# A change to a kernel

A Trainium2 kernel in raw Bass. Each change is traced through the code before it is run; then its result is given, and at the end why.

## The inputs

From the reference program:

~~~python
D_MODEL = 1024
BATCH = 1
SEQ = 256
DEPTH = 2
D_FF = 2816
GDN_HEADS = 8
GDN_DK = 128
GDN_DV = 128
GDN_CONV = 4
CHUNK = 64
CNV_CH = 1024
CNV_K = 31
W_Q = GDN_HEADS * GDN_DK
W_K = GDN_HEADS * GDN_DK
W_V = GDN_HEADS * GDN_DV
W_Z = GDN_HEADS * GDN_DV
W_BETA = GDN_HEADS
W_A = GDN_HEADS
W_GLU = 2 * CNV_CH
W_GATE = 2 * D_MODEL
SPLITS = [int(s) for s in np.cumsum([W_Q + W_K + W_V, W_Z, W_BETA, W_A, W_GLU])]
P_IN = W_Q + W_K + W_V + W_Z + W_BETA + W_A + W_GLU + W_GATE
RMS_EPS = 1e-6
LN_EPS = 1e-5
DEPTH_2 = 4
N_MIXERS = 3
N_GLA = (DEPTH_2 + 2) // 3
N_MLA = (DEPTH_2 + 1) // 3
N_CONV = DEPTH_2 // 3
ALPHA = (2 * DEPTH_2) ** 0.25
BETA = (8 * DEPTH_2) ** -0.25
PLE_DIM = 256
D_FF_2 = 4 * D_MODEL
MAX_OFFSET = 4096
GLA_HEADS = 4
GLA_DK = D_MODEL // 2 // GLA_HEADS
GLA_DV = D_MODEL // GLA_HEADS
GLA_GATE_RANK = 16
GLA_TAU = 16.0
GLA_HK = GLA_HEADS * GLA_DK
GLA_HV = GLA_HEADS * GLA_DV
GLA_IN = 2 * GLA_HK + GLA_HV + D_MODEL + GLA_GATE_RANK
MLA_V = 128
def setup_inputs(seed=0):
    out = dict(first_inputs(seed))
    for name, value in second_inputs(seed + 1).items():
        if name != "x":
            out[name + "_2"] = value
    return out
def setup_inputs(seed=0):
    import zlib
    import numpy as np
    out = dict(_drawn_inputs(seed))
    spreads = {}
    factors = {'ffn1_norm_pre': 3.005,
     'ffn1_norm_post': 4.3,
     'mix_norm_post': 3.378,
     'gdn_norm_w': 4.89,
     'cnv_pw1_b': 4.12,
     'cnv_ln_g': 4.02,
     'cnv_ln_b': 4.433,
     'cnv_b_o': 2.833,
     'ffn2_norm_pre': 5.16,
     'ffn2_norm_post': 7.564,
     'gla_b_gate_2': 8.0,
     'gla_norm_g_2': 8.0,
     'mla_q_norm_2': 8.0,
     'mla_kv_norm_2': 8.0}
    for name, (base, spread) in spreads.items():
        noise = np.random.default_rng([zlib.crc32(name.encode()), seed]).standard_normal(out[name].shape)
        drawn = base * np.exp(spread * noise) if base else spread * noise
        out[name] = __import__('jax').numpy.asarray(drawn.astype(out[name].dtype))
    for name, factor in factors.items():
        out[name] = (out[name] * factor).astype(out[name].dtype)
    return out
~~~

## The kernel

This version passes the check below. Parts that the changes do not touch are left out, as marked.

~~~python
from contextlib import ExitStack
import numpy as np
import concourse.bass as bass
from concourse import mybir
F32 = mybir.dt.float32
F32R = mybir.dt.float32r
I32 = mybir.dt.int32
ALU = mybir.AluOpType
ACT = mybir.ActivationFunctionType
AX = mybir.AxisListType
P = 128
D = 1024
SEQ = 256
NT = SEQ // P
KC = D // P
UW = 1024
# ... lines 17 to 23 stand in the diff
FF1_N = FF1 // 256
FF2_N = 4 * D // BANK
GH, GDK = 8, 128
CH = 64
CONV1 = 4
CONVB = 31
LH, LDV = 4, 256
MH, MN, MR = 8, 128, 64
RMS_EPS, LN_EPS, L2_EPS = 1e-6, 1e-5, 1e-6
ALPHA = (2 * L2) ** 0.25
TAU = 16.0
KINDS = ["gla", "mla", "conv", "gla"]
LEVELS = [1, 2, 4, 8, 16, 32]
NORM_SCALE = float(GDK) ** -0.5
MLA_SCALE = float(MN + MR) ** -0.5
class Columns:
    def __init__(self):
        self.at, self.n, self.parts = {}, 0, []
    def add(self, name, key, count):
        self.at[key] = self.n
        self.parts.append((name, key, count))
        self.n += count
def column_layout():
    c = Columns()
    for i in range(L1):
        c.add("ffn1_norm_pre", ("ffn1", i), KC)
        c.add("mix_norm_pre", ("mix", i), KC)
        c.add("ffn2_norm_pre", ("ffn2", i), KC)
        c.add("gdn_conv_w", ("convw", i), 24 * CONV1)
        c.add("cnv_pw1_b", ("pw1b", i), 16)
        c.add("cnv_dw_w", ("dww", i), KC * CONVB)
        c.add("cnv_dw_b", ("dwb", i), KC)
        c.add("cnv_ln_g", ("lng", i), KC)
        c.add("cnv_ln_b", ("lnb", i), KC)
    c.add("conv_w_2", ("conv3", 0), KC * 3)
    return c
def row_layout():
    rows = []
    for i in range(L1):
        rows.append([("ffn1_norm_post", i)])
        rows.append([("cnv_b_o", i)])
        rows.append([("mix_norm_post", i)])
        rows.append([("ffn2_norm_post", i)])
    for i in range(L2):
        rows.append([("ln_g_2", i, 0), ("ln_b_2", i, 0)])
        rows.append([("ln_g_2", i, 1), ("ln_b_2", i, 1)])
    return rows
def unit_list():
    u = []
    def feature(w, i, col, k=KC, chunks=1):
        u.append(("T", w, i, col, k, chunks))
    def rows(w, i, kc, col=0, width=UW):
        u.append(("R", w, i, kc, col, width))
    def hidden(w, i, left, right):
        for k in range(0, KC, 2):
            u.append(("G", w, i, k, left, right))
    def ffn1(a, b, i):
        for c in range(FF1_N + 1):
            if c < FF1_N:
                hidden(a, i, c * 256, FF1 + c * 256)
            if c:
                for k in range(2):
                    rows(b, i, (c - 1) * 2 + k)
    for i in range(L1):
        ffn1("ffn1_w_in", "ffn1_w_out", i)
        for k in range(KC):
            rows("mix_w_in", i, k, 3072)
        for c in range(KC):
            feature("mix_w_in", i, 4112 + c * P)
            feature("mix_w_in", i, 4112 + 1024 + c * P)
        rows("mix_w_in", i, 0, 4096, 16)
        for c in range(24):
            feature("mix_w_in", i, c * P)
        for col in (4112 + 2048, 4112 + 2048 + BANK, 4112 + 3072, 4112 + 3072 + BANK):
            for k in range(0, KC, 2):
                rows("mix_w_in", i, k, col, BANK)
        for w in ("gdn_w_o", "cnv_w_o", "mix_w_out"):
            for k in range(KC):
                rows(w, i, k)
        ffn1("ffn2_w_in", "ffn2_w_out", i)
# ... lines 104 to 157 left out
    slot, before, turn, after = [], [], [], []
# ... lines 159 to 187 left out
            then = f"mix.{i}" if part == "ffn1" else f"ffn1.{i + 1}" if i + 1 < L1 else f"{KINDS[0]}.0"
            if part == "mix":
                s += [("z", tag), ("glu", tag, i), ("project16", tag), ("qkv", tag, i), ("mixer", tag, i),
                      ("turn", tag + ".y", None), ("gdn_out", tag, i, r), ("project", tag + ".cnv", 4, None),
                      ("blend", tag),
                      ("turn", tag + ".o", None), ("project", tag + ".out", 4, f"ffn2.{i}"),
                      ("post", tag, r + 1, 1.0, f"ffn2.{i}")]
                r += 2
            else:
                s += [("ffn", tag, FF1_N, 2, then), ("post", tag, r, 0.5, then)]
                r += 1
            prev = tag
    for i, kind in enumerate(KINDS):
        tag, mlp, ple = f"{kind}.{i}", f"mlp.{i}", f"ple.{i}"
        then = f"{KINDS[i + 1]}.{i + 1}" if i + 1 < L2 else None
        s += [("begin", tag, prev, None), (kind, tag, i // 3), ("project", tag + ".out", 4, mlp), ("ln", tag, r, mlp),
              ("begin", mlp, tag, None), ("ffn", mlp, FF2_N, 4, None), ("ln", mlp, r + 1, ple),
              ("ple_product", ple), ("begin", ple, mlp, None), ("project", ple + ".g", 0, then), ("ple", ple, i, then)]
        prev, r = ple, r + 2
    return s
GROUP = 4
GROUPS = GH // GROUP
GROUP_STEPS = 12 + 2 * (len(LEVELS) - 1)
PAIR_STEPS = GROUPS * GROUP_STEPS
MAIN_STEPS = NT * PAIR_STEPS
SIDE_STEPS = 2 * 2 * 5 + 2
_LEVELS = (len(LEVELS) - 1) * 2 * GROUPS
SIDE_FIRST = 2
SIDE_AT = [0, 1, 0, 1, 0, 1, 0, 1, 0, 1, 0, 0] + [0] * _LEVELS + [1, 0, 1, 0, 1, 0, 1, 0, 0, 1, 0, 0]
SIDE_AT_END = SIDE_AT[:-12] + [1, 0, 1, 0, 0, 1, 0, 0, 0, 1, 0, 1]
SIDE_STEPS_AT = SIDE_AT * (NT - 1) + SIDE_AT_END
TAPS_AT = [0, 0, 0, 0, 2, 2, 2, 2, 0, 0, 2, 2] + [0, 1, 1, 1] * (len(LEVELS) - 1) + [2, 2, 2, 2, 1, 1, 2, 2, 1, 1, 1, 1]
def pairs(group):
    for t in range(NT):
        both = [group(t, g) for g in range(GROUPS)]
        for _ in range(GROUP_STEPS):
            for one in both:
                next(one)
                yield
        for one in both:
            for _ in one:
                assert False
def interleave(main, side):
    taken = SIDE_FIRST
    for _ in range(SIDE_FIRST):
        next(side)
    for n, _ in enumerate(main):
        if SIDE_STEPS_AT[n]:
            next(side)
            taken += 1
    assert n + 1 == MAIN_STEPS and taken == SIDE_STEPS
    for _ in side:
        assert False
class Signals:
    def __init__(self, nc, ctx, plan):
        self.nc, self.ctx, self.plan = nc, ctx, plan
        self.sems, self.count, self.at = {}, {}, {}
    def sem(self, name):
        if name not in self.sems:
            self.sems[name] = self.ctx.enter_context(self.nc.semaphore(name))
            self.count[name] = 0
        return self.sems[name]
    def up(self, name, *keys, by=1):
        sem = self.sem(name)
        self.count[name] += by
        for key in keys:
            self.at[name, key] = self.count[name]
        return sem, by
    def reached(self, name, key):
        return self.sem(name), self.plan[name, key] if self.plan else 1
def emit(nc, io, plan, last=None):
    UNITS = unit_list()
    STAGES = stage_list()[:last]
    NU = plan["units"] if plan else len(UNITS)
    SLOT, BEFORE, TURN, AFTER = slot_table(UNITS)
    NARROW = narrow_units(UNITS)
    COLS, ROWS = column_layout(), row_layout()
    ctx = ExitStack()
    with ctx:
        sg = Signals(nc, ctx, plan)
# ... lines 268 to 273 stand in the diff
        x = sb("x_res", [P, NT, D])
        xn = sb("xn", [P, NT, D])
        h_hi = sb("h_hi_part", [P, KC, SEQ], F32R)
# ... lines 277 to 285 stand in the diff
        hid_lo = sb("hid_lo_part", [P, 2, 4, SEQ], F32R, ff)
        act_out = sb("act_out", [P, 2, NT, BANK], F32, ff)
        hid = sb("hid", [P, 2, NT, BANK], F32, ff)
        ple_g = sb("ple_g", [P, NT, D], F32, ff)
        ple_y = sb("ple_y", [P, NT, D], F32, ff)
        ple_p = sb("ple_p", [P, 2, SEQ], F32, ff)
        ple_hi = sb("ple_hi_part", [P, 2, SEQ], F32R, ff)
        ple_lo = sb("ple_lo_part", [P, 2, SEQ], F32R, ff)
        ff.close()
        m1 = ExitStack()
        zs = sb("zs", [P, NT, D], F32, m1)
        ga = sb("ga", [P, NT, D], F32, m1)
# ... lines 298 to 307 stand in the diff
        cacc = sb("conv_acc", [P, 2, SEQ], F32, mp)
        mp.close()
        rhs1 = sb("gdn_rhs1", [P, GROUP, 2 * GDK], F32, mw)
        mw.close()
        sig = cacc
        c_hi = sb("conv_hi_part", [P, KC, SEQ], F32R, m1)
        c_lo = sb("conv_lo_part", [P, KC, SEQ], F32R, m1)
        sb("glu_end", [P, 256], F32, m1)
        hc = sb("hc", [P, KC, SEQ], F32, m1)
        hsq = xn[:, :, :].rearrange("p t (c s) -> p (t c) s", s=SEQ)
        W0 = [sb(f"gdn_w{n}", [P, GROUP, GDK], F32, m1) for n in range(8)]
        W1 = [a.rearrange("p (h k) -> p h k", k=GDK) for b in (xn[:, 0, :], xn[:, 1, :], row[:, 0, 1, :], row[:, 1, 1, :])
              for a in (b[:, 0:BANK], b[:, BANK:])]
        GW = [[w[:, :, :] for w in W0], W1]
        rhs0 = sb("gdn_rhs", [P, GROUP, 2 * GDK], F32, m1)
        GRHS = [rhs0, rhs1]
        qkvT = sb("qkvT", [P, 24, SEQ], F32, m1)
        m1.close()
        m2 = ExitStack()
        lqT = sb("lqT", [P, LH, SEQ], F32, m2)
        lkT = sb("lkT", [P, LH, SEQ], F32, m2)
        lv = sb("lv", [P, NT, D], F32, m2)
        lr = sb("lr", [P, NT, D], F32, m2)
        lgw = ExitStack()
        lgT = sb("lgT", [17, SEQ], F32, lgw)
        wgu = sb("wgu", [17, 512], F32, lgw)
        lgw.close()
        lkd = sb("lkd", [P, NT, LH, P], F32, m2)
        la = sb("la", [P, NT, 512], F32, m2)
        lb_ = sb("lb", [P, NT, 512], F32, m2)
        lb_h = lb_[:, :, :].rearrange("p t (a s) -> p (t a) s", s=SEQ)
        LT = sb("LT", [P, LH, SEQ], F32, m2)
        ld = sb("ld", [P, LH, SEQ], F32, m2)
        lqe = sb("lqe", [P, LH, SEQ], F32, m2)
        lke = sb("lke", [P, LH, SEQ], F32, m2)
        lsc = sb("lsc", [P, NT, LH, P], F32, m2)
        lst = sb("lst", [P, LH, LDV], F32, m2)
        lend = sb("lend", [P, LH, 4], F32, m2)
        def tokens_last(ap):
            return ap.rearrange("p t (a s) -> p (t a) s", s=SEQ)
        xn_h = xn[:, :, :].rearrange("p t (a s) -> p t a s", s=SEQ)
        LQ, LK = [lqe[:, :, :], xn_h[:, 0]], [lke[:, :, :], xn_h[:, 1]]
        S = [lst[:, :, :], ld[:, :, :], tokens_last(la[:, :, :])]
        def level_of(n):
            return (n + 1) % 2
        gln = sb("gla_norm", [P, 1, LDV], F32, m2)
        m2.close()
        m3 = ExitStack()
        mw3 = ExitStack()
        mcn = sb("mcn", [P, NT, 512], F32, mw3)
        angle = sb("mla_angle", [P, SEQ], F32, mw3)
        posi = sb("posi", [P, SEQ], I32, mw3)
        turns = sb("mla_turns", [P, 2, SEQ], F32, mw3)
        red = sb("mla_reduced", [P, 2, SEQ], F32, mw3)
        mkr = sb("mkr", [P, SEQ], F32, mw3)
        mw3.close()
        msc = [sb("msc0", [P, MH, P], F32, m3), sb("msc1", [P, MH, SEQ], F32, m3)]
        mc3 = ExitStack()
        mc_hi = sb("mc_hi_part", [P, 4, SEQ], F32R, mc3)
        mc_lo = sb("mc_lo_part", [P, 4, SEQ], F32R, mc3)
        mqs = sb("mqs", [P, 4, SEQ], F32, mc3)
        mc3.close()
        mpT = [sb("mpT0", [P, MH, 1, P], F32, m3), sb("mpT1", [P, MH, NT, P], F32, m3)]
        mkrT = sb("mkrT", [P, SEQ], F32, m3)
        mqnT = sb("mqnT", [P, MH, SEQ], F32, m3)
        mknT = sb("mknT", [P, MH, SEQ], F32, m3)
        mqrT = sb("mqrT", [P, 4, SEQ], F32, m3)
        mv = sb("mv", [P, NT, D], F32, m3)
        rope = sb("rope", [P, 2, SEQ], F32, m3)
        mnorm = sb("mla_norm", [P, 1, 512], F32, m3)
        invf = sb("invf", [P, 1], F32, m3)
        mrow = sb("mla_masked", [1, P + CH], F32, m3)
        mst = sb("mst", [P, 4, NT, MH], F32, m3)
        HEADS = [[[0, 2, 4, 6], [1, 3, 5, 7]], [[0, 2], [1, 3], [4, 6], [5, 7]]]
        SCORE_BANK = [[2, 3], [6, 7, 4, 5]]
# ... lines 383 to 388 stand in the diff
        m4.close()
        wx = ExitStack()
        sb("below", [P, (W_TOP - 3 * 3 * UW * 4 - W_BASE) // 4], F32, wx)
        wx_raw = sb("wx_raw", [P, NS - NS_IN, UW], F32, wx)
        wx_hi = sb("wx_hi_part", [P, NS - NS_IN, UW], F32R, wx)
        wx_lo = sb("wx_lo_part", [P, NS - NS_IN, UW], F32R, wx)
        wx.close()
        def raw_of(s):
            return w_raw[:, s, :] if s < NS_IN else wx_raw[:, s - NS_IN, :]
        def hi_of(s):
            return w_hi[:, s, :] if s < NS_IN else wx_hi[:, s - NS_IN, :]
        def lo_of(s):
            return w_lo[:, s, :] if s < NS_IN else wx_lo[:, s - NS_IN, :]
        def unit_norm(u):
            kind, w, i, k = UNITS[u][:4]
            return [col((w[:4], i), k), col((w[:4], i), k + 1)] if kind == "G" and w.startswith("ffn") else None
        ps = ctx.enter_context(nc.psum_tensor("ps", [P, 8, BANK], F32))
        def acc(bank, t):
            return ps[:, bank + 2 * t:bank + 2 * t + 2, :].rearrange("p a b -> p (a b)")
        def heads_in(bank):
            return ps[:, bank, :].rearrange("p (h k) -> p h k", k=P)
        def pair(bank):
            return ps[:, bank:bank + 2, :].rearrange("p a (b c) -> p (a b) c", c=P)
        w_in = [sg.sem(f"w_in{n}") for n in range(NS)]
        PREV = {tag: (prev, key) for name, tag, prev, key in (x for x in STAGES if x[0] == "begin")}
        def turned_bank(t, b):
            return ps[:, 4 + 2 * t + b, :].rearrange("p (c s) -> p c s", s=P)
        def y_bank(tag, t, b):
            n = 2 * t + b if tag.startswith("gla") else 2 * (1 - t) + b
            return ps[:, n, :].rearrange("p (c s) -> p c s", s=P)
        def hid_bank(c, b):
            return ps[:, 2 * (c % 2) + b, :].rearrange("p (c s) -> p c s", s=SEQ)
        def col(key, n):
            at = COLS.at[key] + n
            return cols[:, at:at + 1]
        def wide(ap, n):
            return ap.rearrange("p (a b) -> p a b", b=1).to_broadcast([P, ap.shape[1], n])
        def slot_of(h):
            return (h % 2) * (MH // 2) + h // 2
        def over(ap, n):
            return ap.rearrange("p (a b) -> p a b", a=1).to_broadcast([P, n, ap.shape[1]])
        block = ctx.enter_context(nc.Block())
        @block.sync
        def _(sp):
            def unit_in(u):
                s = SLOT[u]
                if BEFORE[u] is not None:
                    sp.wait_ge(sg.sem("w_lo"), BEFORE[u] + 1)
                    if s >= NS_IN and any(NARROW[BEFORE[u]:u]):
                        mix = f"mix.{sum(NARROW[n] and not NARROW[n + 1] for n in range(u)) - 1}"
                        sp.wait_ge(*when("y", (mix + ".y", NT - 1)))
                sp.dma_start(raw_of(s), io["weights"][u]).then_inc(w_in[s], 16)
            sp.dma_start(x[:, 0, :], io["x"][:, 0]).then_inc(sg.sem("x_in0"), 16)
            sp.dma_start(const[:, C_ID, :], io["const"][:, C_ID]).then_inc(sg.sem("ident_in"), 16)
            sp.dma_start(cols[:, 0:KC], io["cols"][:, 0:KC]).then_inc(sg.sem("norm_in"), 16)
            unit_in(0)
            unit_in(1)
            sp.dma_start(x[:, 1, :], io["x"][:, 1]).then_inc(sg.sem("x_in1"), 16)
            unit_in(2)
            unit_in(3)
            sp.dma_start(cols[:, KC:], io["cols"][:, KC:]).then_inc(sg.sem("cols_in"), 16)
            for u in range(4, NS):
                unit_in(u)
            sp.dma_start(const[:, C_ID + 1:, :], io["const"][:, C_ID + 1:]).then_inc(sg.sem("const_in"), 16)
            for u in range(NS, NU):
                unit_in(u)
            for t in range(NT):
                sp.wait_ge(*when("x_new", ("end", t)))
                sp.dma_start(io["out"][:, t], x[:, t, :]).then_inc(sg.sem("stored"), 16)
            sp.wait_ge(sg.sem("stored"), 16 * NT)
        @block.tensor
        def _(pe):
            used = [0]
            def mm(out, lhsT, rhs_, start=True, stop=True):
                return nc.tensor.matmul(out, lhsT, rhs_, start=start, stop=stop, skip_group_check=True)
            def next_unit():
                u = used[0]
                used[0] += 1
                pe.wait_ge(sg.sem("w_lo"), u + 1)
                return SLOT[u]
# ... lines 469 to 779 left out
            def conv_spread(tag, n, bank):
                pe.wait_ge(*(when("ln_mean_out", tag) if n == 0 else when("root", tag + ".c")))
                for t in range(NT):
                    last_ = mm(ps[:, bank, t * P:(t + 1) * P],
                               lnm[:, 2 * n + t:2 * n + t + 1].to_broadcast([P, P]), ident)
# ... lines 785 to 1651 left out
        def _(dve):
# ... lines 1653 to 1944 left out
            def side(tag):
# ... lines 1946 to 1955 left out
                V.tensor_copy(lnm[:, 0:2], ps[:, 6, 0:2]).then_inc(*up("ln_mean_out", tag))
# ... lines 1957 to 1961 left out
            def gdn_out(tag, i, r):
# ... lines 1963 to 1969 left out
                V.tensor_scalar(lnm[:, 2:4], ps[:, 2, 0:2], LN_EPS, None, ALU.add).then_inc(*up("mean", tag + ".c"))
# ... lines 1971 to 2362 left out
        def _(pool):
# ... lines 2364 to 2409 left out
            def gdn_out(tag, i, r):
                root(tag + ".c", NT, lnm[:, 2:4])
# ... lines 2412 to 2525 left out
~~~

## The check

Each version is built for the chip and then run in the instruction-level simulator with its race detector on. The run must end, and the outputs must be finite and agree with the reference within bounds. A version can fail by a data race, a semaphore race, a deadlock, NaN or inf, wrong values, a read of memory that it has not written, or a refusal by the build. The simulator fills memory that was never written with NaN and refuses most reads of bytes that still belong to an earlier tile.

## Change 1, to the kernel above

~~~diff
--- before.py
+++ after.py
@@ -17,7 +17,7 @@
 NS_IN = 5
 NS = 8
 LAST = 4
-W_BASE, W_TOP = 128512, 229344
+W_BASE, W_TOP = 129024, 228864
 BANK = 512
 L1, L2 = 2, 4
 FF1 = 2816
@@ -268,6 +268,7 @@
         up, when = sg.up, sg.reached
         def sb(name, shape, dt=F32, stack=ctx):
             return stack.enter_context(nc.sbuf_tensor(name, shape, dt))
+        sb("first_gap", [P, 96])
         w_raw = sb("w_raw", [P, NS_IN, UW])
         w_hi = sb("w_hi_part", [P, NS_IN, UW], F32R)
         w_lo = sb("w_lo_part", [P, NS_IN, UW], F32R)
@@ -277,9 +278,11 @@
         h_lo = sb("h_lo_part", [P, KC, SEQ], F32R)
         const = sb("const", [P, N_CONST, P])
         cols = sb("cols", [P, COLS.n])
+        sb("cols_gap", [P, 56])
         row = sb("row", [P, 2, 2, D])
         neghalf = sb("neghalf", [P, 16])
         st = sb("stats", [P, 4, 32])
+        sb("stats_gap", [P, 112])
         ident = const[:, C_ID, :]
         ff = ExitStack()
         hid_hi = sb("hid_hi_part", [P, 2, 4, SEQ], F32R, ff)
@@ -298,10 +301,11 @@
         gb = sb("gb", [P, NT, D], F32, m1)
         small = sb("small", [P, 24, 16], F32, m1)
         gate = sb("gdn_gate", [P, 12, 40], F32, m1)
+        lnm = sb("conv_ln", [P, 32], F32, m1)
         gnw = sb("gdn_norm", [P, 1, GDK], F32, m1)
-        lnm = sb("conv_ln", [P, 8], F32, m1)
         mw = ExitStack()
         glu = sb("glu", [P, KC, CONVB - 1 + SEQ], F32, mw)
+        sb("glu_gap", [P, 16], F32, mw)
         state = sb("gdn_state", [P, GH, GDK], F32, mw)
         mp = ExitStack()
         pre = sb("conv_pre", [P, 2, CONV1 - 1 + SEQ], F32, mp)
@@ -383,6 +387,7 @@
         m3.close()
         m4 = ExitStack()
         cpad = sb("cpad", [P, KC, 2 + SEQ], F32, m4)
+        sb("cpad_gap", [P, 112], F32, m4)
         cz = sb("cz", [P, KC, SEQ], F32, m4)
         ctmp = sb("ctmp", [P, 2, NT, 256], F32, m4)
         cuh = sb("conv_cu", [P, 2, NT, 256], F32, m4)
~~~

### Trace

1. Hunks in order.
 - `W_BASE, W_TOP` go from 128512, 229344 to 129024, 228864. They are used in the padding `below`.
 - `first_gap` adds 384 B before `w_raw`.
 - `cols_gap` adds 224 B and `stats_gap` 448 B.
 - `lnm` grows from 8 to 32 columns and moves ahead of `gnw`.
 - `glu_gap` adds 64 B after `glu`, inside stack `mw`.
 - `cpad_gap` adds 448 B after `cpad`.
 - No instruction, PSUM bank or semaphore changes.

2. Does the permanent area still end where `W_BASE` says? Known sizes: weights 61440, x/xn/h_hi/h_lo 32768, cols 840 × 4 = 3360, row 16384, neghalf 64, stats 512, together 114528. The gaps add 1056, giving 115584. `N_CONST` and the allocator's first address are not printed. The gaps round to 512 B if that address is 128, and 26 constants then give exactly 129024. The exact total cannot be formed.

3. Does `wx` still clear the mixers that run beside it? `below` spans 228864 − 36864 − 129024 = 62976 B (before 63968).
 - `m2` holds six 4-KiB-class groups: lqT, lkT, lv, lr 24576; lkd, la, lb, LT 16384; ld, lqe, lke 12288; lsc, lst 8192; lend, gln 1088; total 62528.
 - `m3` is about 59424 and `ff` 55296.
 - All lie under 62976, by 448 B at the tightest. This closes.

4. Does `m1` stay within the top? Prefix: zs, ga, gb 24576 + small 1536 + gate 1920 + lnm 128 + gnw 512 = 28672. Then c_hi, c_lo, glu_end 17408 puts `hc` at 46080. W0 is at 54272, rhs0 at 70656, qkvT at 74752, end 99328. `wx` ends at 99840. `wx` starts inside W0[4] as before (the old start 63968 lay in 62368..64416), and its reload waits on `when("y", (mix + ".y", NT - 1))`. The set of tensors under it is the same.

5. Are `lnm` accesses sound? The printed uses are `lnm[:, 0:2]`, `lnm[:, 2:4]` and `lnm[:, 2 * n + t:2 * n + t + 1]`, at most column 3. All are written by the copy or the add under the same name, and 32 columns contain them. This closes.

6. What does `glu_gap` shift inside `mw`? Offsets from the end of gnw:
 - glu 8 × 286 × 4 = 9152, gap to 9216.
 - state to 13312.
 - pre 2 × 259 × 4 = 2072, to 15384.
 - cacc 2048, to 17432.
 - rhs1 takes 13312 to 17408 after `mp.close()`.

 After `mw.close()`, c_hi 8192, c_lo 8192 and glu_end 1024 reach 17408, where `hc` begins. Old figures: cacc ended at 17368 and rhs1 at 17344, both under 17408.

7. So does `cacc` now share bytes with `hc`? Yes. 17432 exceeds 17408 by 24 B, so cacc[:, 1, 250:256] is hc[:, 0, 0:6]. Any rounding of `pre` only widens this. rhs1 ends exactly at hc and is safe.

8. Are the two live together? `sig = cacc` also serves the GLU. The stage list runs `("glu", tag, i)`, `project16`, `qkv`, `mixer`. cacc half 1 is by its name and shape the four-tap accumulator beside `pre`, reused across the 24 qkv chunks. hc is the 31-tap result, whose input glu is complete before qkv. TAPS_AT sums to 12 + 15 + 18 = 45 per token tile, 90 over two. The full work is 8 × 31 = 248 taps, and some are likely placed elsewhere, such as on another engine or before the mixer. Either way nothing printed orders a write of hc chunk 0 after the last read of cacc half 1. Engines run independently unless a semaphore stands between them, as the Trainium skill's architecture page states. The deciding lines are left out.

9. `cpad_gap`: cz moves to 8704..16896, ctmp to 20992, cuh to 25088. cz still crosses into act_out and cuh into hid, as they did by 64 B before; now by 512. Stage order keeps conv between ple.1 and mlp.2, and no new tensor pair arises. This closes.

10. Weighing: the base, `wx`, `lnm` and `cpad` moves hold as far as they can be formed. The one new alias within `m1` is the 24 B or more of cacc over hc chunk 0. If taps begin while qkv still uses cacc, two engines touch those bytes unordered, which the race detector meets before any value comparison. If every hc write falls after qkv is consumed, the version passes. The forecast is a data race, held with moderate confidence because the tap and qkv code is unseen.

Verdict before the run: it fails with a data race (chance of passing: 42 in 100).

### Result

The version failed with a data race.

~~~text
RaceCondition: Single-core race (core 0)
WRITE(conv_acc) without proper synchronization with prior op WRITE(hc) which is DVE instruction #224, but this WRITE is only synchronized with DVE instructions through #213.
Prior Instruction I-23048 : DVE TensorScalarPtr wait:S[conv]>=1 out=[dt.float32@hc_set:[[2048, 128], [1, 256]]] in=[dt.float32@glu_set+1:[[2288, 128], [1, 256]], dt.float32@cols_set+137:[[840, 128], [1, 1]], dt.float32@hc_set:[[2048, 128], [1, 256]]] op0=AluOpType.mult reverse0=False op1=AluOpType.add reverse1=False apply_transpose=False is_tensor_scalar_addr=False is_scalar_tensor_tensor=True is_tensor_tensor_scan=False negate_second_output=False  update:S[conv]++1
Current Instruction I-18191 : ACT Activation wait:S[glu]>=4 out=[dt.float32@conv_acc_set+256:[[512, 128], [1, 256]]] in=[dt.float32@ps_set+2816:[[4096, 128], [1, 256]], dt.float32@cols_set+133:[[840, 128], [1, 1]], 1, 0] func=ActivationFunctionType.Sigmoid  update:S[sig]++1
~~~

## Trying a fix

Steps 7, 8 and 10 found this fault. DVE instruction #224 writes `hc`; the ACT Sigmoid then writes `conv_acc` from element 256, synchronized only through #213. `glu_gap` caused the overlap. The repair must start `hc` past byte 17432; widening `glu_end` does so and keeps the gap.

~~~diff
--- before.py
+++ after.py
@@ -317,5 +317,5 @@
         c_hi = sb("conv_hi_part", [P, KC, SEQ], F32R, m1)
         c_lo = sb("conv_lo_part", [P, KC, SEQ], F32R, m1)
-        sb("glu_end", [P, 256], F32, m1)
+        sb("glu_end", [P, 384], F32, m1)
         hc = sb("hc", [P, KC, SEQ], F32, m1)
         hsq = xn[:, :, :].rearrange("p t (c s) -> p (t c) s", s=SEQ)
~~~

The spacer moves `hc` to 17920 after `gnw`, by the printed sizes, with no rounding, 488 B past `cacc`. Every later `m1` tensor moves by 512 B, so `m1` ends at 99840, exactly where `wx` already fits. `W0[4]` then starts at 62976 with `wx`, which reaches no additional tensor. The remaining risk is a shifted overlap with another stage, or a second fault hidden by the first. Both look small, so a pass is expected. Chance of passing: 90 in 100.

The patched version passed the check.

The run confirms that a wider `glu_end` removes the conflict; the patched version was not run on a chip. The patch cures the fault: `hc` no longer shares bytes with `cacc`, so no order was needed. Two sentences before the run said too much: of the steps named there, step 7 found the shared bytes, while steps 8 and 10 named another pair of uses, and starting `hc` past byte 17432 was not the only repair. It gives up 512 B per partition and no part of the change. Dropping `glu_gap` would also keep `cacc` below `hc`, by the printed sizes, with no rounding, at 17368 against 17408. No run tested the other hunks alone.

## Why change 1 failed

The deciding rule is the message's: writes to shared bytes by two engines need an order. Before the change none was needed, because by the printed sizes, with no rounding by the allocator, `cacc` ended at 17368, 40 B short of `hc` at 17408. A chip would be harmed: the Sigmoid can overwrite running sums, or the tap can overwrite a gate value, and the Trainium skill's architecture page says engines run in parallel unless a semaphore stands between them.

The trace in hindsight. The forecast was right. Steps 6 and 7 decided it: 17432 against 17408 recounts, and `hc` chunk 0 with `cacc` half 1 are the operands named. Step 8 followed the wrong user of the bytes: it took `cacc` as "the four-tap accumulator" of qkv, though the reported write is the GLU's Sigmoid through `sig`, an alias the step had noted. Step 10's condition, taps beginning "while qkv still uses cacc", is therefore not the reported pair. The message shows one of the taps on DVE with no order against a Sigmoid of the GLU. Steps 8 and 10 rested on left-out GLU and tap lines. Step 3 speaks of six groups in `m2` but lists five; its total of 62528 recounts. Step 2's total stayed unformed; the patched version's pass supports that layout in the simulator.

To carry over. When padding is added, or a tensor grows or moves, in one of several allocation stacks that share a region, add up the ends of all branches in bytes. Where two tensors newly share bytes, check every alias of each (here `sig = cacc`) and look for waits that order their uses.
